# A change to a kernel

A Trainium2 kernel in Tile. Each change is traced through the code before it is run; then its result is given, and at the end why.

## The inputs

From the reference program:

~~~python
D_MODEL = 1024
BATCH = 1
SEQ = 2048
DEPTH = 1
CHUNK = 64
Q_BLOCK = 128
N_MEM = 256
EPS = 1e-6
FOX_HEADS = 8
FOX_HEAD_DIM = 64
FOX_WIDTH = FOX_HEADS * FOX_HEAD_DIM
GDN_HEADS = 4
GDN_HEAD_DIM = 128
GDN_WIDTH = GDN_HEADS * GDN_HEAD_DIM
CONV_K = 4
MEM_HEADS = 4
MEM_HEAD_DIM = 128
MEM_WIDTH = MEM_HEADS * MEM_HEAD_DIM
N_BRANCH = 3
BRANCH_WIDTH = 512
IN_SIZES = (FOX_WIDTH, FOX_WIDTH, FOX_WIDTH, FOX_HEADS, FOX_WIDTH,
            GDN_WIDTH, GDN_WIDTH, GDN_WIDTH, GDN_HEADS, GDN_HEADS, GDN_WIDTH,
            MEM_WIDTH, MEM_WIDTH,
            N_BRANCH * D_MODEL)
N_IN = sum(IN_SIZES)
kernel_name = 'hybrid_fox_gdn_memory_gated_merge'
_drawn_inputs = setup_inputs
def setup_inputs(seed: int = 0) -> dict:
    key = jax.random.key(seed)
    ks = jax.random.split(key, 16)
    f32 = jnp.float32
    x = jax.random.normal(ks[0], (BATCH, SEQ, D_MODEL), f32)
    mem = jax.random.normal(ks[1], (BATCH, N_MEM, D_MODEL), f32)
    norm_g = 1.0 + 0.02 * jax.random.normal(ks[2], (DEPTH, D_MODEL), f32)
    w_in = jax.random.normal(ks[3], (DEPTH, D_MODEL, N_IN), f32) * (D_MODEL ** -0.5)
    b_fg = 1.0 + 3.0 * jax.random.uniform(ks[4], (DEPTH, FOX_HEADS), f32)
    b_merge = 0.02 * jax.random.normal(ks[5], (DEPTH, N_BRANCH * D_MODEL), f32)
    conv_w = jax.random.normal(ks[6], (DEPTH, CONV_K, 3 * GDN_WIDTH), f32) * (CONV_K ** -0.5)
    a_log = jnp.log(jax.random.uniform(ks[7], (DEPTH, GDN_HEADS), f32, 1.0, 16.0))
    dt0 = jnp.exp(jax.random.uniform(ks[8], (DEPTH, GDN_HEADS), f32,
                                     float(np.log(1e-3)), float(np.log(1e-1))))
    dt_bias = dt0 + jnp.log(-jnp.expm1(-dt0))
    gdn_norm_g = 1.0 + 0.02 * jax.random.normal(ks[9], (DEPTH, GDN_HEAD_DIM), f32)
    mem_norm_g = 1.0 + 0.02 * jax.random.normal(ks[10], (DEPTH, D_MODEL), f32)
    w_mem_kv = jax.random.normal(ks[11], (DEPTH, D_MODEL, 2 * MEM_WIDTH), f32) * (D_MODEL ** -0.5)
    w_branch = jax.random.normal(ks[12], (DEPTH, N_BRANCH, BRANCH_WIDTH, D_MODEL), f32) * (BRANCH_WIDTH ** -0.5)
    w_out = jax.random.normal(ks[13], (DEPTH, D_MODEL, D_MODEL), f32) * (0.5 * D_MODEL ** -0.5)
    final_norm_g = 1.0 + 0.02 * jax.random.normal(ks[14], (D_MODEL,), f32)
    return {'x': x, 'mem': mem, 'norm_g': norm_g, 'w_in': w_in, 'b_fg': b_fg,
            'b_merge': b_merge, 'conv_w': conv_w, 'a_log': a_log, 'dt_bias': dt_bias,
            'gdn_norm_g': gdn_norm_g, 'mem_norm_g': mem_norm_g, 'w_mem_kv': w_mem_kv,
            'w_branch': w_branch, 'w_out': w_out, 'final_norm_g': final_norm_g}
def setup_inputs(seed=0):
    import zlib
    import numpy as np
    out = dict(_drawn_inputs(seed))
    spreads = {}
    factors = {'mem': 3.612,
     'norm_g': 8.0,
     'b_merge': 21.69,
     'gdn_norm_g': 64.0,
     'mem_norm_g': 8.0,
     'w_mem_kv': 3.419,
     'final_norm_g': 8.257}
    for name, (base, spread) in spreads.items():
        noise = np.random.default_rng([zlib.crc32(name.encode()), seed]).standard_normal(out[name].shape)
        drawn = base * np.exp(spread * noise) if base else spread * noise
        out[name] = __import__('jax').numpy.asarray(drawn.astype(out[name].dtype))
    for name, factor in factors.items():
        out[name] = (out[name] * factor).astype(out[name].dtype)
    return out
~~~

## The kernel

This version passes the check below. Parts that the changes do not touch are left out, as marked.

~~~python
import collections
import heapq
import itertools
from contextlib import ExitStack
import concourse.bass as bass
import concourse.tile as tile
from concourse import mybir
from concourse.masks import make_identity
from concourse._compat import with_exitstack
F32 = mybir.dt.float32
F32R = mybir.dt.float32r
BF16 = mybir.dt.bfloat16
# ... lines 13 to 17 left out
P = 128
EPS = 1e-6
INF = float("inf")
class Plan:
# ... lines 22 to 34 left out
    def op(self, eng, dur, after=0.0):
# ... lines 36 to 38 left out
    def act(self, n, after=0.0):
        return self.op("act", 0.17 + 0.00085 * n, after)
    def dve(self, n, after=0.0):
        return self.op("dve", 0.15 + 0.00105 * n, after)
    def pool(self, n, after=0.0):
        return self.op("pool", 0.19 + 0.0022 * n, after)
    def dma(self, kb=0.0, after=0.0):
# ... lines 46 to 49 left out
    def add(self, gen, first=False):
        part = [gen, None]
        try:
            part[1] = next(gen)
        except StopIteration:
            return
        self.parts.insert(0 if first else len(self.parts), part)
    def run(self, last):
        last = [last, next(last)]
# ... lines 59 to 61 left out
        while self.parts or last or self.events:
            while self.events and self.events[0][0] <= self.pe:
                heapq.heappop(self.events)[2]()
            order = self.parts + ([last] if last else [])
            for part in order:
                if when(part) <= self.pe:
                    break
            else:
                self.pe = min([when(part) for part in order] + [e[0] for e in self.events[:1]], default=self.pe)
                if self.pe == INF:
                    raise RuntimeError("the parts wait for each other")
                continue
# ... lines 74 to 76 left out
            except StopIteration:
                if part is last:
                    last = None
# ... lines 80 to 83 left out
        self.pl, self.left, self.asked = pl, n, collections.deque()
# ... lines 85 to 99 left out
        self.pl, self.q = pl, collections.deque()
# ... lines 101 to 104 left out
        while any(f is fn for f, _ in self.q):
# ... lines 106 to 109 left out
class Ring:
# ... lines 111 to 114 left out
    def take(self, name):
        k = self.i % len(self.free)
        self.i += 1
        self.free[k] = INF
# ... lines 119 to 122 left out
class Banks:
    class User:
# ... lines 125 to 129 left out
        def take(self, name):
# ... lines 131 to 134 left out
            b.free[k] = self.mine[k] = INF
# ... lines 136 to 148 left out
def tile_trunk(ctx, tc, x, mem, norm_g, w_in, w_v, w_lg, b_fg, b_mg, conv_w, a_log, dt_b,
               gdn_g, mem_g, w_kv, w_br, w_out, final_g, out):
    nc = tc.nc
    S, D = x.shape
    NM = mem.shape[0]
    KT = D // P
    NG = S // 512
# ... lines 156 to 158 left out
    pl = Plan()
    const = ctx.enter_context(tc.tile_pool(name="const", bufs=1))
    dram = ctx.enter_context(tc.tile_pool(name="dram", bufs=1, space=DRAM))
# ... lines 162 to 174 left out
    def move(dst, src, kb=0.0, after=0.0):
        nc.sync.dma_start(dst, src)
        return pl.dma(kb, after)
# ... lines 178 to 192 left out
    dzb = [dram.tile([P, 4, 512], F32, name=f"dzb{g}") for g in range(NG)]
# ... lines 194 to 214 left out
        after = pl.op("act", 1.6, after)
# ... lines 216 to 224 left out
    HA = list(range((NG + 1) // 2))
    HB = list(range((NG + 1) // 2, NG))
# ... lines 227 to 235 left out
    hready = [INF] * NG
    hhalf = [INF] * 2
# ... lines 238 to 306 left out
    def there(*cells):
        return lambda: max(c[2] if c else INF for c in cells)
# ... lines 309 to 499 left out
    mem_s = {"left": 4 * NG, "kv": 0, "q": 0, "pr": 0, "y": 0, "PT": 0, "nready": INF, "ready": INF}
# ... lines 501 to 504 left out
    def part_memory():
# ... lines 506 to 511 left out
        with tc.tile_pool(name="mn", bufs=1) as mn:
# ... lines 513 to 520 left out
            yield (lambda: 0.0 if mem_s["kv"] == 8 else INF), 0.0
        with tc.tile_pool(name="mm", bufs=2) as mp:
            mem_s.update(mp=mp, ready=pl.pe + 1.0)
            yield (lambda: 0.0 if mem_s["left"] == 0 else INF), 0.0
# ... lines 525 to 539 left out
        pt, kb = rc.take("ptkv")
# ... lines 541 to 555 left out
    def part_mem_attn(n, g, h, qh, ql, tq):
        mp, mkh, mkl, mvh, mvl = (mem_s[n] for n in ("mp", "mkh", "mkl", "mvh", "mvl"))
        yield (lambda: 0.0 if mem_s["pr"] == n and mem_s["y"] >= n - 1 else INF), 0.0
# ... lines 559 to 561 left out
        for t2 in range(2):
# ... lines 563 to 570 left out
            st = mp.tile([P, 4, 2], F32, tag="mst", name="mst")
            nc.vector.tensor_reduce(st[:, 0], psc, AX.X, ALU.max)
            nc.vector.tensor_scalar(st[:, 1], st[:, 0], -msc, None, ALU.mult)
            t1 = pl.op("dve", 0.8, pl.pe + pl.LAT)
            pr = mp.tile([P, 2, NM], F32, tag="pr", name="pr")
            for a in range(2):
                nc.scalar.activation(pr[:, a], psc[:, a], AF.Exp, bias=st[:, 1, a:a + 1], scale=msc,
                                     accum_out=st[:, 2, a:a + 1])
            t1 = pl.op("act", 1.0, t1)
            rc.done(kb, t1)
            nc.vector.reciprocal(st[:, 3], st[:, 2])
            for a in range(2):
                nc.vector.tensor_scalar(pr[:, a], pr[:, a], st[:, 3, a:a + 1], None, ALU.mult)
            prs.append((pr, pl.op("dve", 0.6, t1)))
        for t2 in range(2):
            pr, t1 = prs[t2]
            yield later(t1, rc.when, lambda: 0.0 if mem_s["PT"] == n else INF), 0.44
# ... lines 588 to 600 left out
        po, kb = rc.take("pom")
# ... lines 602 to 609 left out
        yield later(e - AHEAD, lambda: 0.0 if mem_s["y"] == n else INF), 0.0
# ... lines 611 to 620 left out
    def part_gdn_a():
        with tc.tile_pool(name="ga", bufs=2) as ga:
            nxt = {}
            def load_chunk(c):
                g, cc = divmod(c, 4)
                kqv = ga.tile([P, 12, P], F32, tag="kqv", name="kqv")
                move(kqv, dgq[g][:, cc], 768)
                Gb = ga.tile([P, 4, P], F32, tag="Gb", name="Gb")
                nxt[c] = kqv, Gb, move(Gb, dG[g][:, cc * P:(cc + 1) * P].partition_broadcast(P), 256) + 1.0
            for c in range(NCH):
                g, cc = divmod(c, 4)
                yield (lambda: 0.0 if ("conv", g) in done else INF), 0.0
# ... lines 633 to 720 left out
    v_s = {"left": KT // 2, "ready": INF, "done": False}
# ... lines 722 to 756 left out
    def part_gdn_inv():
        with tc.tile_pool(name="gi", bufs=1) as gi:
            load_wv(gi)
            NB = CPS * 16
            for s in range(NSET):
# ... lines 762 to 766 left out
                tmp = gi.tile([NB, 32, 32], F32, tag="tmp", name="tmp")
                for i in range(1, 32):
                    yield t1 - AHEAD, 0.0
                    nc.vector.tensor_tensor(tmp[:, 0:i, 0:i], E[:, 0:i, 0:i],
                                            E[:, 0:i, i].unsqueeze(1).to_broadcast([NB, i, i]), ALU.mult)
                    nc.vector.tensor_reduce(E[:, 0:i, i], tmp[:, 0:i, 0:i], AX.X, ALU.add, negate=True)
                    t1 = pl.op("dve", 0.5 + 0.0033 * i * i, t1 - pl.LAT)
                yield t1 - AHEAD, 0.0
                nc.vector.tensor_copy(tmp, E.rearrange("p j i -> p i j"))
# ... lines 776 to 778 left out
                t1 = move(dinv[s][:, 1], tmp.rearrange("p j i -> p (j i)"), 512)
            yield t1 + 1.0, 0.0
            yield (lambda: 0.0 if v_s["done"] else INF), 0.0
    def part_gdn_b():
        gbs = ExitStack()
        gb = gbs.enter_context(tc.tile_pool(name="gb", bufs=1))
        dd = gb.tile([P, 2, 4, P], F32, name="dd")
        nc.gpsimd.memset(dd, 0.0)
        St0 = gb.tile([P, 4, P], F32, tag="St", name="St0", bufs=2)
        nc.gpsimd.memset(St0, 0.0)
        inv = {}
        st = {"S": St0, "lev": 0, "chain": 0, "out": 0}
        def tmp(nm, tag, n):
            return gb.tile([P, 4, P], F32, tag=tag, name=nm, bufs=n)
        def levels():
            for c in range(NCH):
                s, c8 = divmod(c, CPS)
                yield (lambda: 0.0 if st["chain"] >= c - 1 else INF), 0.0
                U = tmp("U", "U", 2)
                move(U, dau[c][:, :, 0, :], 256)
                for b in range(4):
                    r0 = c8 * 16 + b * 4
                    for t in range(2):
                        t1 = move(dd[32 * b:32 * b + 32, t, :, 32 * b:32 * b + 32],
                                  dinv[s][r0:r0 + 4, t, :].rearrange("h (j i) -> j h i", i=32), 64)
                t1 += 4.0 if c == 0 else 1.0
                yield t1, 0.0
                U32 = tmp("U32", "lv", 2)
                nc.gpsimd.tensor_tensor(U32, U, m32.unsqueeze(1).to_broadcast([P, 4, P]), ALU.mult)
                t1 = pl.pool(512, t1)
                yield later(t1, rg.when), 0.88
                pB, kb = rg.take("pB")
                pB = four(pB)
                for h in range(4):
                    nc.tensor.matmul(pB[:, h], U32[:, h], dd[:, 1, h], start=True, stop=True)
                Bs = tmp("Bs", "lv", 2)
                nc.scalar.copy(Bs, pB)
                t1 = pl.act(512, pl.pe + pl.LAT)
                rg.done(kb, t1)
                yield later(t1, rg.when), 0.88
                pP, kb = rg.take("pP")
                pP = four(pP)
                for h in range(4):
                    nc.tensor.matmul(pP[:, h], Bs[:, h], dd[:, 0, h], start=True, stop=True)
                E = tmp("E", "E", 2)
                nc.vector.tensor_tensor(E, dd[:, 0], pP, ALU.subtract)
                t1 = pl.dve(512, pl.pe + pl.LAT)
                rg.done(kb, t1)
                yield later(t1, rg.when), 0.44
                pT, kb = rg.take("pT")
                pT = four(pT)
                for h in range(4):
                    nc.tensor.transpose(pT[0:64, h, 0:64], E[0:64, h, 0:64], ident[0:64, 0:64])
                ET = gb.tile([64, 4, 64], F32, tag="ET", name="ET")
                nc.scalar.copy(ET, pT[0:64, :, 0:64])
                t1 = pl.act(256, pl.pe + pl.LAT)
                rg.done(kb, t1)
                yield later(t1, rg.when), 0.88
                pB2, kb = rg.take("pB2")
                pB2 = four(pB2)
                for h in range(4):
                    nc.tensor.matmul(pB2[:, h, 0:64], U[0:64, h, :], ET[:, h], start=True, stop=True)
                B2 = gb.tile([P, 4, 64], F32, tag="B2", name="B2")
                nc.scalar.copy(B2[64:128], pB2[64:128, :, 0:64])
                t1 = pl.act(256, pl.pe + pl.LAT)
                rg.done(kb, t1)
                yield later(t1, rg.when), 0.88
                pE, kb = rg.take("pE")
                pE = four(pE)
                for h in range(4):
                    nc.tensor.matmul(pE[0:64, h, 0:64], B2[64:128, h], E[64:128, h, 64:128], start=True, stop=True)
                nc.vector.tensor_scalar(E[0:64, :, 64:128], pE[0:64, :, 0:64], -1.0, None, ALU.mult)
                t1 = pl.dve(256, pl.pe + pl.LAT)
                rg.done(kb, t1)
                inv[c] = (E, t1)
        def chain():
            yield pl.pe + 2.0, 0.0
            for c in range(NCH):
                g, cc = divmod(c, 4)
                yield (lambda: 0.0 if st["out"] >= c - 1 else INF), 0.0
                KQ = gb.tile([P, 8, P], F32, tag="KQ", name="KQ")
                move(KQ, dkq[c], 512)
                KV = gb.tile([P, 8, P], F32, tag="KV2", name="KV2")
                move(KV, dkv[c], 512)
                Aq = tmp("Aq", "Aq", 1)
                td = move(Aq, dau[c][:, :, 1, :], 256)
                zb = tmp("zb", "zb", 1)
                move(zb, dzb[g][:, :, cc * P:(cc + 1) * P], 256)
                St = st["S"]
                yield later(td, lambda: inv[c][1] - 1.5 if c in inv else INF, rc.when), 0.88
                E, te = inv[c]
                pZ, kb = rc.take("pZ")
                pZ = four(pZ)
                for h in range(4):
                    nc.tensor.matmul(pZ[:, h], KQ[:, h], St[:, h], start=True, stop=True)
                X = tmp("X", "ch", 3)
                nc.vector.tensor_tensor(X, KV[:, 4:8], pZ, ALU.subtract)
                t1 = pl.dve(512, pl.pe + pl.LAT)
                rc.done(kb, t1)
                Se = tmp("Se", "ch", 3)
                nc.gpsimd.tensor_tensor(Se, St, bc(EGL[:, c, :], P), ALU.mult)
                ts = pl.pool(512, pl.pe)
                yield later(t1, te, rc.when), 0.88
                pY, kb = rc.take("pY")
                pY = four(pY)
                for h in range(4):
                    nc.tensor.matmul(pY[:, h], E[:, h], X[:, h], start=True, stop=True)
                Y = tmp("Y", "ch", 3)
                nc.scalar.copy(Y, pY)
                t1 = pl.act(512, pl.pe + pl.LAT)
                rc.done(kb, t1)
                yield later(t1, rc.when), 0.88
                pS, kb = rc.take("pS")
                pS = four(pS)
                for h in range(4):
                    nc.tensor.matmul(pS[:, h], KV[:, h], Y[:, h], start=True, stop=True)
                Sn = tmp("Sn", "St", 2)
                nc.vector.tensor_tensor(Sn, Se, pS, ALU.add)
                t2 = pl.dve(512, max(pl.pe + pl.LAT, ts))
                rc.done(kb, t2)
                yield later(t1, rg.when), 1.75
                pO, kb = rg.take("pO")
                pO = four(pO)
                for h in range(4):
                    nc.tensor.matmul(pO[:, h], KQ[:, 4 + h], St[:, h], start=True, stop=False)
                    nc.tensor.matmul(pO[:, h], Aq[:, h], Y[:, h], start=False, stop=True)
                st["S"] = Sn
                st["chain"] = c + 1
                pl.add(tail(c, pO, kb, zb))
        def tail(c, pO, kb, zb):
            g, cc = divmod(c, 4)
            so = gb.tile([P, 4], F32, tag="so", name="so")
            jk = gb.tile([P, P], F32, tag="jk2", name="jk2")
            for h in range(4):
                nc.scalar.activation(jk, pO[:, h], AF.Square, accum_out=so[:, h:h + 1])
            t1 = pl.op("act", 1.9, pl.pe + pl.LAT)
            yield t1 - AHEAD, 0.0
            nc.vector.scalar_tensor_tensor(so, so, 1.0 / P, WQ[:, c, :], ALU.mult, ALU.add)
            t1 = pl.op("dve", 0.3, t1)
            ro = gb.tile([P, 4], F32, tag="ro", name="ro")
            t1 = yield from rsqrt(gb, ro, so, 4, "gb", t1)
            ob = tmp("ob", "ob", 1)
            nc.vector.tensor_tensor(ob, pO, bc(ro, P), ALU.mult)
            t1 = pl.dve(512, t1)
            rg.done(kb, t1)
            yield later(t1, rc.when), 0.44
            pR, kb = rc.take("pR")
            pR = four(pR)
            for h in range(4):
                nc.tensor.transpose(pR[:, h], ob[:, h], ident)
            nc.vector.scalar_tensor_tensor(zb, pR, gn_col, zb, ALU.mult, ALU.mult)
            e = pl.dve(512, pl.pe + pl.LAT)
            rc.done(kb, e)
            yield e - AHEAD, 0.0
            hi, lo = ob.bitcast(F32R), zb.bitcast(F32R)
            nc.scalar.copy(hi, zb)
            e = pl.act(512, e)
            nc.gpsimd.tensor_sub(lo, zb, ob)
            e = pl.pool(512, e)
            yield e, 0.0
            for i, v in enumerate((ob, zb)):
                move(dyb[g][:, :, i, cc * P:(cc + 1) * P], v, 256, e)
            st["out"] = c + 1
        pl.add(chain())
        pl.add(levels())
        yield (lambda: 0.0 if st["out"] == NCH else INF), 0.0
        gbs.close()
    def part_fox():
        yield (lambda: 0.0 if state["gates_a"] else INF), 0.0
        ps1.close()
        fs = ExitStack()
        psx = fs.enter_context(tc.tile_pool(name="psx", bufs=2, space=PSUM))
        ro, rq, banks = Ring(psx, "o", 1), Ring(psx, "q", 1), Banks(psx, "s", 4)
        rs, rp = banks.user(3), banks.user(3)
        LAG = 3
        fx = fs.enter_context(tc.tile_pool(name="fx", bufs=1))
        NK, NQ = 6, 4
        KA = [fx.tile([P, 512], F32R, name=f"KA{i}") for i in range(NK)]
        KB = [fx.tile([P, 512], F32R, name=f"KB{i}") for i in range(NK)]
        QA = [fx.tile([P, 512], F32R, name=f"QA{i}") for i in range(NQ)]
        QB = [fx.tile([P, 512], F32R, name=f"QB{i}") for i in range(NQ)]
        blk = fx.tile([P, 4, P], F32, name="blk")
        Vs = [fx.tile([P, 4, 192], F32R, name=f"Vs{i}") for i in range(NK)]
        ones = fx.tile([P, P], F32R, name="ones")
        mneg = fx.tile([P, 512], F32, name="mneg")
        nc.gpsimd.memset(mneg, 0.0)
        nc.gpsimd.affine_select(mneg[:, 384:512], mneg[:, 384:512], [[-1, P]], ALU.is_ge, -1e30, base=0,
                                channel_multiplier=1)
        mnegT = fx.tile([P, P], F32, name="mnegT")
        nc.gpsimd.memset(mnegT, 0.0)
        nc.gpsimd.affine_select(mnegT, mnegT, [[1, P]], ALU.is_ge, -1e30, base=0, channel_multiplier=-1)
        for i in range(NQ):
            nc.vector.memset(QA[i][64:128].bitcast(F32), 0.0)
            nc.vector.memset(QA[i][64:66].bitcast(F32), -1.0)
        for i in range(NK):
            nc.vector.memset(KA[i][64:128].bitcast(F32), 0.0)
            nc.vector.memset(KA[i][64:68].bitcast(F32), 1.0)
            nc.vector.memset(KA[i][96:100].bitcast(F32), -1.0)
            nc.gpsimd.memset(Vs[i][:, :, P:192].bitcast(F32), 2.0)
        nc.vector.memset(ones.bitcast(F32), 2.0)
        nc.gpsimd.memset(blk, 1.0)
        nc.gpsimd.affine_select(blk, blk, [[-1, 4], [0, P]], ALU.is_ge, 0.0, base=-96, channel_multiplier=1)
        nc.gpsimd.affine_select(blk, blk, [[1, 4], [0, P]], ALU.is_ge, 0.0, base=96, channel_multiplier=-1)
        mts = [fx.tile([P, 100], F32R, name=f"mt{i}") for i in range(2)]
        for i in range(2):
            nc.vector.memset(mts[i].bitcast(F32), 0.0)
        kready, vready, qready, mready = {}, {}, {}, {}
        st = {"s": 0, "pv": 0, "L": 0, "gate": 0}
        NU = 8 * NG
        def kv(h, g):
            return (NG * h + g) % NK
        def free(h, g):
            i = NG * h + g - NK
            return 0 if i < 0 else NG * (i // NG + 1)
        def prep():
            for h in range(8):
                hp, hj = divmod(h, 2)
                r = slice(64 * hj, 64 * hj + 64)
                for g in range(NG):
                    yield (lambda: 0.0 if st["s"] >= free(h, g) else INF), 0.0
# ... lines 999 to 1003 left out
                    yield (lambda: 0.0 if st["pv"] >= free(h, g) else INF), 0.0
# ... lines 1005 to 1016 left out
        def maxima():
            load_q(0)
            load_q(1)
            for n in range(NU):
# ... lines 1021 to 1023 left out
                for ck in range(G + 1):
                    for j in range(4):
                        w = 512 if ck < G else (j + 1) * P
                        yield later(qready[n], lambda: kready.get((h, ck), INF), rs.when), max(0.11, 0.000455 * w)
# ... lines 1028 to 1047 left out
                if n + 2 < NU:
                    yield (lambda: 0.0 if st["s"] >= n + 3 - NQ else INF), 0.0
                    load_q(n + 2)
        z_feed = Feed(pl, 2)
        def sums(n, oS, acc, ta):
# ... lines 1053 to 1055 left out
            yield (lambda: ta if st["L"] == n else INF), 0.0
# ... lines 1057 to 1067 left out
            st["L"] = n + 1
# ... lines 1069 to 1112 left out
                plo = fx.tile([P, 512], F32R, tag="pl", name="plo", bufs=LAG + 1)
# ... lines 1114 to 1118 left out
        def values():
            for n in range(NU):
# ... lines 1121 to 1124 left out
                yield (lambda: mready.get(n, INF) if st["L"] >= n - 2 and st["gate"] >= n - 1 else INF), 0.0
# ... lines 1126 to 1131 left out
                def add(t, c0, w, ph, t1):
                    def f():
                        if t:
                            nc.gpsimd.tensor_add(acc[:, c0:512], acc[:, c0:512], ph[:, 0:w].bitcast(F32))
                        else:
                            nc.gpsimd.tensor_copy(acc, ph.bitcast(F32))
                        fill["ta"] = pl.pool(w, t1)
                    pl.at(t1 - 0.4, f)
                for t in range(NT + LAG):
                    if t < NT:
# ... lines 1142 to 1160 left out
                        if t == NT - 1:
                            st["s"] = n + 1
                    if t >= LAG:
# ... lines 1164 to 1168 left out
                        yield later(lambda: item[5] if len(item) > 4 else INF,
                                    lambda: vready.get((h, item[0] // 4), INF)), 2 * max(0.11, 0.000455 * item[2])
# ... lines 1171 to 1174 left out
                yield (lambda: 0.0 if n < OB or n - OB in stored else INF), 0.0
# ... lines 1176 to 1186 left out
                st["pv"] = n + 1
                if n < NU - LAST:
                    pl.at(tl + 1.0, lambda n=n, oS=oS: move(dL[n][0:1], oS[64:65], 2))
                def gate(oT=oT, za=za, e=e):
                    nc.gpsimd.tensor_mul(oT, oT, za)
                    pl.pool(512, e)
                    st["gate"] += 1
# ... lines 1194 to 1199 left out
        yield (lambda: 0.0 if state["pv"] == NU else INF), 0.0
# ... lines 1201 to 1237 left out
    def in_job(j, evac, groups=None, **kw):
        groups = range(NG) if groups is None else groups
        return Job(w_in[j if j < 8 else j - 4], f"in{j}_{list(groups)[0]}", groups, hx, evac, **kw)
    def dense():
# ... lines 1242 to 1275 left out
        mr = lambda g: mem_s["ready"] if mem_s["q"] - mem_s["PT"] < 2 else INF
# ... lines 1277 to 1279 left out
        jobs += [in_job(28 + i, ev_silu(dzb, i)) for i in range(4)]
# ... lines 1281 to 1385 left out
        def fox_at(n):
            return lambda: 0.0 if state["pv"] >= n else INF
        ya = {}
        adone = [False] * (NG + 1)
        def load_ya():
            for g in range(NG):
                yield (lambda: 0.0 if (adone[g - 2] if g > 1 else not g or adone[-1]) else INF), 0.0
# ... lines 1393 to 1415 left out
        yield (lambda: 0.0 if state["fox"] else INF), 0.0
# ... lines 1417 to 1443 left out
        def new_merged(u):
            merged[u] = [f3.tile([P, KT, 256], F32R, tag=t, name=t, bufs=2) for t in ("mh", "ml")] + [0.0]
        def branch_half(u):
            g, v = divmod(u, 2)
            cs = slice(256 * v, 256 * v + 256)
            for k in range(4):
                yield (lambda: 0.0 if (g, k) in ya else INF), 0.0
            new_merged(u)
            for d in range(0, 8, 2):
                yield ra.when, 0.0
                if todo:
                    load_pair(*todo.popleft())
                for _ in range(min(2, len(wo_left))):
                    load_wo(wo_left.popleft())
                    if not wo_left:
                        move(fg, final_g.partition_broadcast(P), 512)
                gt, pp = pairs.popleft()
                ps, kb = ra.take("pba")
                ps = ps.rearrange("p (a n) -> p a n", a=2)
                for a in range(2):
                    for k in range(4):
                        yield there(W[0, d + a], ya[g, k]), 0.36
                        wh, wl, _ = W[0, d + a]
                        yh, yl, _ = ya[g, k]
                        nc.tensor.matmul(ps[:, a], wh[:, k, :], yh[:, cs], start=(k == 0), stop=False)
                        nc.tensor.matmul(ps[:, a], wh[:, k, :], yl[:, cs], start=False, stop=False)
                        nc.tensor.matmul(ps[:, a], wl[:, k, :], yh[:, cs], start=False, stop=(k == 3))
                gt, e, w = gated(ps, (gt, pp))
                ra.done(kb, e)
                halves(u, d, 2, gt, w)
            adone[g], adone[-1] = v == 1, True
        tiles = {"on": 0, "done": 0}
        def finish(row, xt, s2, e):
            yield e - AHEAD, 0.0
            ss = f3.tile([P, 1], F32, tag="ss3", name="ss3", bufs=2)
            nc.vector.tensor_tensor(ss, s2[:, 0:1], s2[:, 1:2], ALU.add)
            nc.vector.tensor_scalar(ss, ss, 1.0 / D, EPS, ALU.mult, ALU.add)
            rs = f3.tile([P, 1], F32, tag="rs3", name="rs3", bufs=2)
            e = yield from rsqrt(f3, rs, ss, 1, "f3", pl.op("dve", 0.4, e))
            for hf in range(2):
                cs = slice(hf * 512, (hf + 1) * 512)
                nc.vector.scalar_tensor_tensor(xt[:, cs], xt[:, cs], rs, fg[:, cs], ALU.mult, ALU.mult)
                e = pl.dve(512, e)
                yield e - AHEAD, 0.0
                move(out[row:row + P, cs], xt[:, cs], 256, e)
            tiles["done"] += 1
        def out_half(u):
            mh, ml, tm = merged.pop(u)
            for t in range(2):
                row = u * 256 + t * P
                n = tiles["on"]
                yield (lambda: 0.0 if tiles["done"] >= n - 1 else INF), 0.0
                tiles["on"] += 1
                xt = f3.tile([P, D], F32, tag="x3", name="x3", bufs=2)
                move(xt, x[row:row + P, :], 512)
                ts = slice(t * P, (t + 1) * P)
                jk = None
                s2 = f3.tile([P, 2], F32, tag="s23", name="s23", bufs=2)
                for hf in range(2):
                    cs = slice(hf * 512, (hf + 1) * 512)
                    yield later(tm, ro.when), 0.0
                    ps, kb = ro.take("pout")
                    for k in range(KT):
                        yield (lambda: wo.get(k, INF)), 0.68
                        nc.tensor.matmul(ps, mh[:, k, ts], woh[:, k, cs], start=(k == 0), stop=False)
                        nc.tensor.matmul(ps, mh[:, k, ts], wol[:, k, cs], start=False, stop=False)
                        nc.tensor.matmul(ps, ml[:, k, ts], woh[:, k, cs], start=False, stop=(k == KT - 1))
                    nc.vector.tensor_tensor(xt[:, cs], xt[:, cs], ps, ALU.add)
                    e = pl.dve(512, pl.pe + pl.LAT)
                    ro.done(kb, e)
                    if jk is None:
                        jk = f3.tile([P, D], F32, tag="ld3", name="jk3", bufs=2)
                    nc.scalar.activation(jk[:, cs], xt[:, cs], AF.Square, accum_out=s2[:, hf:hf + 1])
                    e = pl.act(512, e)
                pl.add(finish(row, xt, s2, e), True)
        for u in range(2 * NG):
            yield from branch_half(u)
            if u:
                yield from out_half(u - 1)
        yield from out_half(2 * NG - 1)
# ... lines 1524 to 1529 stand in the diff
    w = np.asarray(i["w_in"])[0]
    wd = np.concatenate([w[:, 0:1024], w[:, 1544:3592], w[:, 3600:]], axis=1)
    wl = np.concatenate([w[:, 1536:1544], w[:, 3592:3600]], axis=1)
    def chunks(m):
        k, n = m.shape
        return c(m.reshape(k // P, P, n // P, P).transpose(2, 1, 0, 3))
    wb = np.asarray(i["w_branch"])[0]
    return {
        "x": c(np.asarray(i["x"])[0]),
        "mem": c(np.asarray(i["mem"])[0]),
        "norm_g": c(np.asarray(i["norm_g"])[0]),
        "w_in": chunks(wd),
        "w_v": c(w[:, 1024:1536].reshape(8, P, 512).transpose(1, 0, 2)),
        "w_lg": c(wl.reshape(8, P, 16).transpose(1, 0, 2)),
        "b_fg": c(np.asarray(i["b_fg"]).reshape(8, 1)),
        "b_mg": c(np.asarray(i["b_merge"]).reshape(24, P).T),
        "conv_w": c(np.asarray(i["conv_w"])[0].reshape(4, 12, P).transpose(2, 1, 0)),
        "a_log": c(np.asarray(i["a_log"]).reshape(4, 1)),
        "dt_b": c(np.asarray(i["dt_bias"]).reshape(4, 1)),
        "gdn_g": c(np.asarray(i["gdn_norm_g"]).reshape(P, 1)),
        "mem_g": c(np.asarray(i["mem_norm_g"])[0]),
        "w_kv": chunks(np.asarray(i["w_mem_kv"])[0]),
        "w_br": c(np.stack([chunks(wb[n]) for n in range(3)])),
        "w_out": c(np.asarray(i["w_out"])[0].reshape(8, P, 1024)),
        "final_g": c(np.asarray(i["final_norm_g"])),
    }
def kernel(**inputs):
    import concourse.bacc as bacc
    from concourse.bass_utils import run_bass_kernel_spmd
    nc = bacc.Bacc("TRN2", target_bir_lowering=False, num_devices=1)
    arrays, args = {}, []
    for name, a in _layout(inputs).items():
        arrays[f"in_{name}"] = a
        args.append(nc.dram_tensor(f"in_{name}", a.shape, mybir.dt.from_np(a.dtype), kind="ExternalInput").ap())
    S, D = arrays["in_x"].shape
    args.append(nc.dram_tensor("out_0", (S, D), F32, kind="ExternalOutput").ap())
    with tile.TileContext(nc) as tc:
        tile_trunk(tc, *args)
    r = run_bass_kernel_spmd(nc, [arrays], core_ids=[0])
    return r.results[0]["out_0"].reshape(1, S, D)
~~~

## The check

Each version is built for the chip and then run in the instruction-level simulator with its race detector on. The run must end, and the outputs must be finite and agree with the reference within bounds. A version can fail by a data race, a semaphore race, a deadlock, NaN or inf, wrong values, a read of memory that it has not written, or a refusal by the build. The simulator fills memory that was never written with NaN and refuses most reads of bytes that still belong to an earlier tile. Tile gives a tile its slot at its first write; tiles of one tag take their slots in the order in which the code first writes them, while other ready work may be reordered; a deadlock over slots is found when the kernel is built. The race detector takes semaphore waits and drains, with what follows from them, as order. Queue order serves between TensorE's matmuls and transposes, except in the row-tile case below; on another engine it does not order a compute instruction's write after an earlier compute instruction's read, whatever the distance. It also counts as data races, when nothing orders them, two engines on one PSUM bank and 32-partition quadrant, reads included; two matmuls from different row tiles of one tiling mode into one bank and quadrant; and two Pool instructions in which different Q7 cores both read or both write the same 16 partitions, the cores being counted from each operand's start partition. A wait on an engine's compute instruction covers its earlier compute instructions. Most reads of SBUF or PSUM bytes last written under another tensor's name are refused, padding included.

## Change 1, to the kernel above

~~~diff
--- before.py
+++ after.py
@@ -1524,6 +1524,14 @@
         bs.close()
     pl.add(part_side())
     pl.run(dense())
+    before = {}
+    for i in list(nc.cur_bb.bb.instructions):
+        if "Pool" in type(i).__name__:
+            continue
+        if i.engine in before:
+            tc.add_manual_dep(i, before[i.engine].name, mybir.DependencyInfo(
+                mybir.DependencyClass.NoSync, mybir.DependencyReason.DATA), reason="order")
+        before[i.engine] = i
 def _layout(i):
     import numpy as np
     c = np.ascontiguousarray
~~~

### Trace

1. The diff has one hunk, placed after `pl.run(dense())` at the end of `tile_trunk`. It walks `nc.cur_bb.bb.instructions`, skips any instruction whose class name contains "Pool", and adds a `NoSync` edge from each remaining instruction to the previous one on the same `i.engine`. It adds no tile, tag, PSUM bank, shape, operand or semaphore, so no space sum is needed.

2. Is the call legal where it stands? `kernel` calls `tile_trunk(tc, *args)` inside `with tile.TileContext(nc) as tc:`, and scheduling happens on leaving that block, so the edges come before scheduling. The arguments are an instruction, a name, a `DependencyInfo` and a reason, which is the documented form of `tc.add_manual_dep`. `mybir` is imported at the top.

3. Can the new edges close a cycle with data edges? Number the instructions 0..N-1 in trace order. The first instruction on an engine only fills `before`. Each later one, k, gets an edge to some j < k, up to the last. Read-after-write, write-after-read and write-after-write edges also point from a later to an earlier traced instruction. All edges descend, so these alone form no cycle.

4. Can a slot wait close one? With each engine pinned to trace order, a tile's first write needs the previous holder of that slot released. If any access to the old holder were traced after that write on the same engine, the two would wait on each other. Each printed tag is run below.

5. Tag "ch", 3 slots: chunk 0 writes X, Se, Y into slots 0, 1, 2. Their last readers are the `pY` matmuls, `Sn = Se + pS`, and the `pO` matmuls with `Y[:, h]`. All are traced in chunk 0, before chunk 1 writes X. Chunk 7 and the last chunk repeat this. Tag "St", 2 slots: St0, then Sn(0). Sn(1) needs St0, last read by `pO` of chunk 0, and Sn(c) needs Sn(c-2), last read in chunk c-1.

6. Tag "zb", 1 slot, is the tight one. The gate is `st["out"] >= c - 1`, so chunk c may start while `tail(c-1)` is unfinished (`st["out"] = c` is set only at its end). For c = 1 the gate is 0 >= 0, open at once. `chain` then traces `move(zb, dzb[g]...)` for zb(1) on `nc.sync`, while `tail(0)` has only just been added by `pl.add(tail(c, pO, kb, zb))`. `add` runs it to its first yield, which covers the Square activations only.

7. Which comes first in trace order? After `pl.add`, the same generator step continues to chunk 1's gate, which yields 0.0, so `chain` is ready immediately. `tail(0)` still has five or more yields at future times before `move(dyb[g][:, :, i, ...], v, 256, e)` with `v = zb`. That store reads zb(0) and is issued on `nc.sync` through `move`. So the load of zb(1) is traced before the store of zb(0), both on the sync engine.

8. Follow it. The load of zb(1) is its first write and needs the only "zb" slot (`tmp("zb", "zb", 1)` passes `bufs=1`). The slot is released after every accessor of zb(0), including the store. The new chain of edges makes that store depend on the load of zb(1), through the sync instructions between them. Load waits for release, release waits for store, store waits for load. Without the edges the scheduler could place the store first while the load waited; the edges remove that freedom.

9. Does the skip spare them? It tests `type(i).__name__`, and a `dma_start` instruction on `nc.sync` is neither a pool marker nor named for that engine, so both DMAs are chained. The same pattern recurs for every c up to NCH-1.

10. Remaining places. "KQ", "KV2" and "Aq" are read only inside `chain`, before the next load. For "x3", 2 slots, `tiles["done"] >= n - 1` means tile n-2 is stored before tile n loads. For "E", 2 slots, `st["chain"] >= c - 1` puts E(c-2)'s readers earlier. The rings and the fox loads sit in lines that are left out. `NoSync` edges remove no wait, so no race arises from them.

11. Weighing: the slot cycle on "zb" follows from printed lines and holds on every schedule, since the trace order is fixed. A slot deadlock is found at build time, ahead of any simulation. A refusal over the internal attributes is possible but not shown by the code. The forecast is a deadlock between the zb(1) load and the zb(0) store.

Verdict before the run: it deadlocks (chance of passing: 12 in 100).

### Result

The version deadlocked.

~~~text
DeadlockException: Deadlock detected!
Tile zb_9505 (needed by I-9506, InstDMACopy from kernel.py::176) is waiting for a slot of tag 'zb' (without tag= or offset=, a tile's tag is its name) of pool 'gb' (bufs=1); all of that tag's slots are held by zb_9301.
If the tiles on a line above must be live at the same time, raise bufs= for their tag or give some of them another tag.
  line 1574, in kernel: with tile.TileContext(nc) as tc:
~~~

## Trying a fix

Steps 6 to 8 found this: zb_9505 is the next chunk's load I-9506, and zb_9301 still owes its `dyb` store on the sync engine. A repair must trace that store first; gating on `st["out"] >= c` needs no second buffer, and also orders `ob`.

~~~diff
--- before.py
+++ after.py
@@ -863,6 +863,4 @@
                 Aq = tmp("Aq", "Aq", 1)
                 td = move(Aq, dau[c][:, :, 1, :], 256)
-                zb = tmp("zb", "zb", 1)
-                move(zb, dzb[g][:, :, cc * P:(cc + 1) * P], 256)
                 St = st["S"]
                 yield later(td, lambda: inv[c][1] - 1.5 if c in inv else INF, rc.when), 0.88
@@ -897,4 +895,7 @@
                 t2 = pl.dve(512, max(pl.pe + pl.LAT, ts))
                 rc.done(kb, t2)
+                yield (lambda: 0.0 if st["out"] >= c else INF), 0.0
+                zb = tmp("zb", "zb", 1)
+                move(zb, dzb[g][:, :, cc * P:(cc + 1) * P], 256)
                 yield later(t1, rg.when), 1.75
                 pO, kb = rg.take("pO")
~~~

When `zb` of chunk c is loaded, `tail(c-1)` has been traced to its end, so every release its slot needs lies earlier on each engine. The wait stands before `pO` is taken, and `tail(c-1)` needs nothing from chunk c, so the plan should not stall. No bytes are added. The changed trace order may expose another one-slot tag in left-out lines, since the message names only the first stuck place; that is the main risk. Chance of passing: 66 in 100.

The patched version passed the check.

The pass confirms that the order edges stand once the `zb` load waits for the previous tail; the patched version was not run on a chip. The patch cures the cycle, but it traces the load of `zb` after the chunk's `pZ`, `pY` and `pS` matmuls, and since the gate stands in `chain`, `pO` of chunk c is traced only after `tail(c-1)` has ended. "must trace that store first" is too strong: with a second slot, `st["out"] >= c - 1` would also release the older tile in time. The gain for `ob` was not tested alone.

## Why change 1 failed

A tile gets its slot at its first write, as the check states, and the slot is free only after the holder's last access. Where the tag has no other slot that can come free, and that access and the next tile's first write stand on one engine pinned to trace order, the access must therefore be traced first. Before the change no edge pinned the sync order, so the store could be scheduled ahead of the load.

On a chip. The build stops while the instructions are being ordered, so no program exists and nothing reaches a chip.

The trace in hindsight. Steps 6 to 8 decided it. Step 4's "Each printed tag is run below" is false. Steps 5 to 10 run "ch", "St", "zb", "KQ", "KV2", "Aq", "x3" and "E", but not "so", "jk2", "ob", "U", "lv", "ET", "B2" and other printed tags. Step 7's "five or more yields" holds if `rsqrt`, whose body is left out, yields at least once. Its "ready immediately" rests on the partly left-out `Plan.run`, and step 9 rests on a guessed class name. The message settles step 9 with `InstDMACopy`, which lacks "Pool". The build also got as far as slot allocation without refusing the attributes that step 11 doubts. The patched version keeps the edges and leaves the slots of "ch", "St", "KQ", "E" and "x3" as they were, which agrees with steps 5 and 10.

To carry over. When a change pins each engine to trace order, check every tag whose slots are reused for an access of the slot's holder that is traced after the next tile's first write on the same engine, or on another engine behind an instruction that waits for that write. A load and a store on one DMA queue in separate generators are a case to look at first.
